# A change to a kernel

A Trainium2 kernel in Tile. Each change is traced through the code before it is run; then its result is given, and at the end why.

## The inputs

From the reference program:

~~~python
D_MODEL = 1024
BATCH = 1
SEQ = 256
DEPTH = 2
GRID_W = 64
N_META = 16
HEAD_DIM = 64
ATTN_HEADS = 8
ATTN_KV_HEADS = 2
ATTN_GROUP = ATTN_HEADS // ATTN_KV_HEADS
ATTN_WIDTH = ATTN_HEADS * HEAD_DIM
ATTN_KV_WIDTH = ATTN_KV_HEADS * HEAD_DIM
NA_HEADS = 8
NA_WIDTH = NA_HEADS * HEAD_DIM
NA_KH_MAX = 8
NA_KW = 16
Q_BLOCK = 128
ROPE_THETA = 10000.0
EPS = 1e-6
IN_SPLITS = (ATTN_WIDTH, ATTN_KV_WIDTH, ATTN_KV_WIDTH, ATTN_WIDTH,
             NA_WIDTH, NA_WIDTH, NA_WIDTH, NA_WIDTH, D_MODEL, D_MODEL)
IN_COLS = ATTN_WIDTH * 2 + ATTN_KV_WIDTH * 2 + NA_WIDTH * 4 + D_MODEL * 2
N_A = DEPTH // 2
N_B = DEPTH - N_A
M_HEADS = 4
M_DQK = 128
M_DV = D_MODEL // M_HEADS
M_CHUNK = 64
M_SPLITS = [M_HEADS * M_DQK, 2 * M_HEADS * M_DQK, 2 * M_HEADS * M_DQK + M_HEADS * M_DV,
            2 * M_HEADS * M_DQK + 2 * M_HEADS * M_DV, 2 * M_HEADS * M_DQK + 2 * M_HEADS * M_DV + M_HEADS]
M_IN = 2 * M_HEADS * M_DQK + 2 * M_HEADS * M_DV + 2 * M_HEADS
A_HEADS = 8
def setup_inputs(seed=0):
    out = dict(first_inputs(seed))
    for name, value in second_inputs(seed + 1).items():
        if name != "x":
            out[name + "_2"] = value
    return out
def setup_inputs(seed=0):
    import zlib
    import numpy as np
    out = dict(_drawn_inputs(seed))
    spreads = {}
    factors = {'norm_g': 4.826,
     'q_norm_g': 8.0,
     'k_norm_g': 8.0,
     'na_rpb': 6.885,
     'a_h_norm_2': 4.104,
     'kv_norm_2': 8.0,
     'k_norm_2': 8.0,
     'b_norm_2': 8.0,
     'b_q_norm_2': 8.0,
     'f_conv_b_2': 5.003}
    for name, (base, spread) in spreads.items():
        noise = np.random.default_rng([zlib.crc32(name.encode()), seed]).standard_normal(out[name].shape)
        drawn = base * np.exp(spread * noise) if base else spread * noise
        out[name] = __import__('jax').numpy.asarray(drawn.astype(out[name].dtype))
    for name, factor in factors.items():
        out[name] = (out[name] * factor).astype(out[name].dtype)
    return out
~~~

## The kernel

This version passes the check below. Parts that the changes do not touch are left out, as marked.

~~~python
from contextlib import ExitStack
import concourse.bass as bass
import concourse.tile as tile
from concourse import mybir
from concourse._compat import with_exitstack
F32 = mybir.dt.float32
F32R = mybir.dt.float32r
AF = mybir.ActivationFunctionType
OP = mybir.AluOpType
AX = mybir.AxisListType.X
PSUM = bass.MemoryType.PSUM
D = 1024
KD = 8
NG = 256
NM = 16
NT = NG + NM
# ... lines 17 to 21 left out
RAW_BUFS = 5
RING = 4
UMAX = 1032
CHUNK = 1032
POOL_LO = 4
PRM = {}
# ... lines 28 to 34 left out
NPRM = _off
CST = {}
CSW = {"c0": 0, "c1": 0, "c2": 0}
for _s, _n, _w in (("c0", "ident", 128), ("c0", "tri", 128), ("c1", "blk", 2), ("c1", "cosA", NT), ("c1", "sinA", NT),
                   ("c1", "namask", 320), ("c2", "cosB", NG), ("c2", "sinB", NG), ("c2", "cmask", 384)):
    CST[_n] = (_s, CSW[_s], _w)
    CSW[_s] += _w
# ... lines 42 to 54 stand in the diff
    u += [("a_in", m) for m in (4, 0, 5, 1, 6, 2, 7, 3)]
    u += [("a_in", m) for m in range(16, 24)]
# ... lines 57 to 68 left out
def ucols(key):
    if key[0] == "a_xv":
        return 1032
    if key[0] == "down":
        return (8, 8, 6)[key[3]] * 128
    return 1024
# ... lines 75 to 85 left out
def body(ctx: ExitStack, tc: tile.TileContext, wall: bass.AP, xin: bass.AP, prm: bass.AP, cst: bass.AP,
         rpb: bass.AP, bgate: bass.AP, out: bass.AP, dbg=None):
    nc = tc.nc
    V, A, P_, T = nc.vector, nc.scalar, nc.gpsimd, nc.tensor
    ctx.enter_context(tc.manual_schedule())
    const = ctx.enter_context(tc.tile_pool(name="const", bufs=1))
    wraw = ctx.enter_context(tc.tile_pool(name="wraw", bufs=RAW_BUFS))
# ... lines 93 to 95 left out
    small = ctx.enter_context(tc.tile_pool(name="small", bufs=4))
    scr = ctx.enter_context(tc.tile_pool(name="scr", bufs=2))
# ... lines 98 to 100 left out
    live = []
# ... lines 102 to 117 left out
    def new_bank(tag):
        t = psum.tile([128, 512], F32, name="ps_" + tag, tag=tag, bufs=NB[tag])
        e = [t, False]
        out_banks[tag].append(e)
        return t
    def free(t):
        for q in out_banks.values():
            for e in q:
                if e[0] is t:
                    e[1] = True
                    return
        raise AssertionError
    def bank(tag="mm"):
        settle(lambda: avail(tag))
        return new_bank(tag)
    def bank_any(tags):
        settle(lambda: any(avail(t) for t in tags))
        return new_bank([t for t in tags if avail(t)][0])
# ... lines 136 to 141 left out
    UN = plan()
    CH = chunks(UN)
# ... lines 144 to 154 left out
    raw_t, split_t = {}, {}
    st = {"dma": 0, "hi": 0, "lo": 0, "use": 0, "n_up": 0}
    def dma_chunk():
        ci = st["dma"]
        if ci >= len(CH):
            return
        n = sum(ucols(u) for u in CH[ci])
        t = wraw.tile([128, CHUNK], F32, name="raw", tag="raw")
        nc.sync.dma_start(out=t[:, :n], in_=wall[ch_off[ci]:ch_off[ci] + 128 * n].rearrange("(p c) -> p c", p=128))
        raw_t[ci] = t
        st["dma"] += 1
    def hi_next():
        i = st["hi"]
        if i >= len(UN):
            return
        u = UN[i]
        ci, p, _ = chunk_of[u]
# ... lines 172 to 178 stand in the diff
        i = st["lo"]
        if i >= len(UN):
            return
        u = UN[i]
        ci, p, last = chunk_of[u]
        n = ucols(u)
# ... lines 185 to 192 stand in the diff
            del raw_t[ci]
            dma_chunk()
    def take(key):
        i = st["use"]
# ... lines 197 to 207 left out
    prm_sb = const.tile([128, NPRM], F32, name="prm_sb")
    def C(name):
        s_, o_, w_ = CST[name]
        return cst_sb[s_][:, o_:o_ + w_]
    def G(name, i=0):
        o_, _ = PRM[name]
# ... lines 214 to 232 stand in the diff
    bg_sb = const.tile([128, 8], F32, name="bg_sb")
    P_.dma_start(out=bg_sb, in_=bass.AP(tensor=bgate.tensor, offset=bgate.offset, ap=[[0, 128], [1, 8]]))
    ones = const.tile([128, 2], F32, name="ones")
    P_.memset(ones, 1.0)
    mhalf = const.tile([128, 8], F32, name="mhalf")
    P_.memset(mhalf, -0.5)
    ident = C("ident")
    def mm3(ps, hi, lo, c0, x, n, start, stop):
        settle(lambda: x.ready)
        h_ = hi[:, c0:c0 + 128]
# ... lines 243 to 245 left out
    def hi_of(dst, s, gain=None, imm=1.0):
        if gain is not None:
            A.activation(dst, s, AF.Identity, scale=gain)
        else:
            A.activation(dst, s, AF.Copy, scale=imm)
    def lo_of(dst, hi, s, gain=None, imm=1.0):
        if gain is not None:
            V.scalar_tensor_tensor(dst, s, gain, hi.bitcast(F32), op0=OP.mult, op1=OP.subtract)
        elif imm == 1.0:
            V.tensor_sub(dst, s, hi.bitcast(F32))
        else:
            V.scalar_tensor_tensor(dst, s, imm, hi.bitcast(F32), op0=OP.mult, op1=OP.subtract)
    class Stat:
# ... lines 259 to 269 stand in the diff
    def tok_tiles(n):
        return [0, 128, 144] if n == NT else [0, 128]
    class Norm:
        ready = False
    def stat_mm(ps, acc, tt):
        for j, t0 in enumerate(tt):
            T.matmul(ps[:, 2 * j:2 * j + 2], lhsT=acc[:, t0:t0 + 128], rhs=ones, start=(j == 0), stop=True,
                     skip_group_check=True)
    def col(ps, nt):
        return ps[:, 0:2 * nt].rearrange("p (a b) -> p a b", b=2)[:, :, 0]
# ... lines 280 to 289 stand in the diff
        yield
        R.ms = small.tile([128, 3], F32, name="ms", tag="ms")
        V.tensor_scalar(R.ms[:, :nt], col(ps, nt), 1.0 / D, EPS, op0=OP.mult, op1=OP.add)
        free(ps)
        R.rc = small.tile([128, 3], F32, name="rc", tag="rc", bufs=2)
        P_.tensor_tensor(R.rc[:, :nt], R.ms[:, :nt], mhalf[:, :nt], op=OP.pow)
        yield
        ps = yield from gbank("t")
        bcast_mm(ps, R.rc, tt)
        yield
        R.rb = act.tile([128, NT], F32, name="rb", tag="rb", bufs=1)
# ... lines 301 to 309 stand in the diff
        first = group > 1
        i = 0
        while i < len(keys):
            g = keys[i:i + (group if first else 1)]
            w, pss = {}, {}
            cut = K - defer if first else K
            for k_ in g:
                w[k_] = take(k_)
                pss[k_] = bank("mm")
                for k in range(cut):
                    mm3(pss[k_], *w[k_], 128 * k, xs[k], nfun(k_), k == 0, k == K - 1)
                slot()
            if first:
                for k_ in g:
                    for k in range(cut, K):
                        mm3(pss[k_], *w[k_], 128 * k, xs[k], nfun(k_), k == 0, k == K - 1)
                    slot()
            for k_ in g:
                live.append(evac(k_, pss[k_]))
            i += len(g)
            first = False
    def launch(gens, every=1):
        for g in gens:
            live.append(g)
            for _ in range(every):
                yield
    with ExitStack() as b1:
        p1 = b1.enter_context(tc.tile_pool(name="p1", bufs=1))
        p2 = b1.enter_context(tc.tile_pool(name="p2", bufs=2))
        load_cst(p1, "c1")
# ... lines 340 to 345 stand in the diff
                    off = (l * 4 + r) * 32 * RPB_W + RPB_PAD - 16 - 8 * hf
                    nc.sync.dma_start(
                        out=bm[hf][32 * r:32 * r + 32].rearrange("p h i c -> p (h i) c")[:, :, 0:40],
                        in_=bass.AP(tensor=rpb.tensor, offset=rpb.offset + off, ap=[[1, 32], [RPB_W, 32], [1, 40]]))
        def mask_bias():
            mk = C("namask").rearrange("p (a c) -> p a c", a=2)
            for h in range(8):
                for hf in range(2):
# ... lines 354 to 362 stand in the diff
            A.activation(sq[:, :n], ps[:, :n], AF.Square)
            free(ps)
            yield
            p = yield from gbank("t")
            for j, t0 in enumerate(tt):
                T.matmul(p[:, 2 * j:2 * j + 2], lhsT=sq[:, t0:t0 + 128], rhs=C("blk"), start=(j == 0), stop=True,
                         skip_group_check=True)
# ... lines 370 to 385 left out
            if q:
# ... lines 387 to 393 left out
                if n == NT:
                    pb = yield from gbank("t")
                    for hh in range(2):
                        T.matmul(pb[64 * hh:64 * hh + 64, 0:16], lhsT=rq[:, 4 + hh:5 + hh].to_broadcast([128, 64]),
                                 rhs=ident[:, 112:128], start=True, stop=True, skip_group_check=True)
                    yield
# ... lines 400 to 405 stand in the diff
            for j, t0 in enumerate(tt):
                for hh in range(2):
                    T.matmul(pb[64 * hh:64 * hh + 64, t0:t0 + 128],
                             lhsT=rq[:, 2 * j + hh:2 * j + hh + 1].to_broadcast([128, 64]), rhs=ident,
                             start=True, stop=True, skip_group_check=True)
            yield
            ka, k2, kl = k
# ... lines 413 to 418 stand in the diff
                A.copy(k2[kv][s_], ka[s_])
                A.copy(k2[kv][64 - 64 * kv:128 - 64 * kv], ka[s_])
            yield
            for kv in range(2):
                s_ = slice(64 * kv, 64 * kv + 64)
                V.tensor_sub(kl[s_], ka[s_], k2[kv][s_].bitcast(F32))
# ... lines 425 to 445 stand in the diff
                    yield
                R.e1 = small.tile([128, 3], F32, name="e1", tag="e1", bufs=2)
# ... lines 448 to 459 left out
            qs = [[p1.tile([128, NT], F32R, name=f"qs{t}_{kv}", tag=f"qs{2 * t + kv}")[:, :NG] for kv in range(2)] for t in range(4)]
            rqs = [p1.tile([128, 6], F32, name=f"rqs{t}") for t in range(4)]
            qam = p1.tile([128, 64], F32, name="qam") if not last else None
# ... lines 463 to 471 stand in the diff
                z = p2.tile([128, NT], F32, name="z", tag="z")
                V.tensor_mul(z[:, :nq], ps[:, :nq], R.rb[:, :nq])
# ... lines 474 to 477 left out
                V.scalar_tensor_tensor(dst[:, :nq], th[:, :nq], 1.0, z[:, :nq], op0=OP.add, op1=OP.mult)
                done.add(key)
# ... lines 480 to 490 stand in the diff
            def evac(key, ps):
# ... lines 492 to 511 left out
                        vm_ = small.tile([128, 16], F32, name="om", tag="om")
# ... lines 513 to 528 left out
                elif m < 14:
                    t = m - 10
                    for hf in range(2):
                        V.scalar_tensor_tensor(
                            qb[t][:, hf].rearrange("p (r c) -> p r c", r=4),
                            ps[:, 0:256].rearrange("p (r c) -> p r c", r=4)[:, :, 32 * hf:32 * hf + 32][:, :, ::-1], 0.125,
# ... lines 535 to 565 stand in the diff
                    free(ps)
# ... lines 567 to 574 stand in the diff
                    V.scalar_tensor_tensor(to, po[:, 0:256], 0.5, sv[:, 0:256], op0=OP.mult, op1=OP.mult)
# ... lines 576 to 582 left out
                free(po)
                hi_of(x.hi[:, 0:256], to)
                yield
# ... lines 586 to 598 stand in the diff
                    yield
                p = yield from gbank("s")
                T.matmul(p[0:64, :NT], lhsT=qam[0:64, :], rhs=ka[0:64, :], start=True, stop=True)
                T.matmul(p[64:128, 0:NG], lhsT=qam[64:128, :], rhs=ka[64:128, 16:NT], start=True, stop=True,
                         skip_group_check=True)
                T.matmul(p[64:128, NG:NT], lhsT=qam[64:128, :], rhs=ka[64:128, 0:16], start=False, stop=True,
                         skip_group_check=True)
                yield
                nmx = small.tile([128, 2], F32, name="nmx", tag="nmx")
                V.tensor_reduce(nmx[:, 0:1], p[:, :NT], AX, OP.max, negate=True)
                pt = p2.tile([128, 2 * NT], F32, name="ptg", tag="ptp0", bufs=2)[:, :NT]
# ... lines 610 to 613 left out
                rs = small.tile([128, 2], F32, name="rs", tag="rs")
                V.reciprocal(rs[:, 0:1], sm[:, 0:1])
                V.tensor_scalar(pt, pt, rs[:, 0:1], None, op0=OP.mult)
                tp = yield from gbank("t")
                for kt in range(2):
# ... lines 619 to 625 stand in the diff
                po = yield from gbank("t")
                for kt in range(3):
                    kk = 128 if kt < 2 else 16
                    for kv in range(2):
                        c_ = slice(64 * kv, 64 * kv + 64)
                        T.matmul(po[64 * kv:64 * kv + 64, 0:64], lhsT=vt[:, kt, c_] if kt < 2 else vtn[:, c_],
                                 rhs=ptT[0:kk, 128 * kt + 64 * kv:128 * kt + 64 * kv + 64],
                                 start=(kt == 0), stop=(kt == 2))
# ... lines 634 to 640 stand in the diff
                def score(kv):
                    q = qs[t][kv]
                    ps = []
                    for j in range(2):
                        p = yield from gbank("s")
                        c = slice(128 * j, 128 * j + 128)
                        s_ = slice(64 * kv, 64 * kv + 64)
# ... lines 648 to 657 left out
                    nb = small.tile([128, 2], F32, name="nmx", tag="nmx")
# ... lines 659 to 665 left out
                    rs = small.tile([128, 2], F32, name="rs", tag="rs")
# ... lines 667 to 670 left out
                def tr(kv):
                    tp = yield from gbank("t")
                    for kt in range(2):
                        for j in range(2):
                            c0 = (NT + 16) * kv + 128 * kt
# ... lines 676 to 682 stand in the diff
                ps0 = yield from score(0)
# ... lines 684 to 713 left out
            def na_meta():
# ... lines 715 to 717 left out
                for t in range(4):
                    T.matmul(p[32 * t:32 * t + 32, 0:16], lhsT=qbd[t],
                             rhs=kb[t][:, 0].rearrange("p (i c) -> p i c", i=4)[:, :, 40:44], start=True, stop=True,
                             tile_position=(0, 32 * t))
# ... lines 722 to 728 stand in the diff
                A.activation(pv, p[:, 0:16].rearrange("p (i c) -> p i c", i=4), AF.Exp, bias=nmx[:, 0:1],
# ... lines 730 to 732 left out
                rs = small.tile([128, 2], F32, name="rs", tag="rs")
                V.reciprocal(rs[:, 0:1], sm[:, 0:1])
                V.tensor_scalar(pv, pv, rs[:, 0:1], None, op0=OP.mult)
                tp = yield from gbank("t")
# ... lines 737 to 743 stand in the diff
                po = yield from gbank("t")
                for t in range(4):
                    for kt in range(2):
                        kk = 128 if kt == 0 else 48
                        for hh in range(2):
                            c0 = 128 * kt + 32 * t + 16 * hh
                            T.matmul(po[64 * hh:64 * hh + 64, 16 * t:16 * t + 16],
                                     lhsT=vn[t][0:kk, 2 * kt, 64 * hh:64 * hh + 64], rhs=ptT[0:kk, c0:c0 + 16],
                                     start=(t == 0 and kt == 0), stop=(kt == 1), skip_group_check=True)
# ... lines 753 to 759 stand in the diff
                s_ = slice(64 * hh, 64 * hh + 64)
                ps = yield from gbank("s")
                for hf in range(2):
                    T.matmul(ps[:, 256 * hf:256 * hf + 176], lhsT=qb[t][s_, hf], rhs=kb[t][s_, hf], start=(hf == 0),
                             stop=True, skip_group_check=True)
# ... lines 765 to 810 stand in the diff
                yield from finish_o(po, sb[t], ob[t], 0, True, None)
            def attn():
                if not last:
# ... lines 814 to 825 left out
                sb.extend(p1.tile([128, NT], F32, name=f"sb{t}", tag=f"sa{t}") for t in range(4))
# ... lines 827 to 829 left out
                for t in range(4):
                    for hh in range(2):
                        while not done >= {10 + t, 14 + t, 18 + t}:
# ... lines 833 to 846 stand in the diff
            xm = [X(k) for k in range(KD)]
# ... lines 848 to 904 left out
    N = NG
# ... lines 906 to 918 left out
    with ExitStack() as b2:
        q1 = b2.enter_context(tc.tile_pool(name="q1", bufs=1))
# ... lines 921 to 929 left out
        R = Norm()
        fl = set()
# ... lines 932 to 937 stand in the diff
            for j in range(2):
                T.matmul(ps[:, 8 + 2 * j:10 + 2 * j], lhsT=stat2.acc[:, tt[j]:tt[j] + 128], rhs=ones, start=False,
                         stop=True, skip_group_check=True)
# ... lines 941 to 949 left out
            R.rc = small.tile([128, 3], F32, name="rc", tag="rc", bufs=2)
# ... lines 951 to 964 left out
            for m in range(8):
                P_.tensor_mul(H[m][:, :N], H[m][:, :N], rb1)
                yield
# ... lines 968 to 977 stand in the diff
                for j in range(3):
                    c = slice(W3 * j, W3 * j + W3)
                    T.matmul(pss[i][j][:, :W3], lhsT=xh, rhs=hi[:, c], start=(k == 0), stop=False)
                    T.matmul(pss[i][j][:, :W3], lhsT=xh, rhs=lo[:, c], start=False, stop=False)
                for j in range(3):
                    c = slice(W3 * j, W3 * j + W3)
                    T.matmul(pss[i][j][:, :W3], lhsT=xl, rhs=hi[:, c], start=False, stop=(k == 7))
            slot()
        settle(lambda: R.ready)
# ... lines 987 to 1002 stand in the diff
        EB = q1.tile([128, 4, 384], F32, name="EB")
# ... lines 1004 to 1007 left out
        def gates():
            f = gt[:, :, 4:8]
            ig = gt[:, :, 0:4]
            mk = lambda nm: q1.tile([128, 2, 4], F32, name=nm)
            af = mk("g_af")
# ... lines 1013 to 1019 stand in the diff
            z = mk("g_z")
# ... lines 1021 to 1035 stand in the diff
            T.matmul(ps[:, 4:8], lhsT=tri, rhs=lf[:, 1], start=False, stop=True, skip_group_check=True)
            yield
            B = mk("g_B")
# ... lines 1039 to 1096 left out
        def mhead(h):
# ... lines 1098 to 1157 left out
            free(tp)
            yield
            for d_ in range(2):
# ... lines 1161 to 1168 stand in the diff
        stat = Stat("a")
        settle(lambda: "x0" in fl)
        proj([("a_out", m) for m in range(8)], xy, lambda k_: N, residual([xs], stat, ["fn0"]), defer=2)
# ... lines 1172 to 1174 left out
    def ffn(l, xs, stat, finish):
        with ExitStack() as fs:
            f1 = fs.enter_context(tc.tile_pool(name=f"f1_{l}", bufs=1))
# ... lines 1178 to 1182 left out
                def __init__(self, j):
                    self.hi = f1.tile([128, N], F32R, name=f"gh{j}")
                    self.lo = f1.tile([128, N], F32R, name=f"gl{j}")
                    self.ready = False
            gx = [GX(j) for j in range(KF)]
            R = norm(stat, N)
# ... lines 1189 to 1255 left out
    stat = nstat
    if dbg:
        dbg("F0", [H[m][:, :N] for m in range(8)])
    with ExitStack() as b3:
# ... lines 1260 to 1262 left out
        R = norm(stat, N)
# ... lines 1264 to 1334 left out
            nmx = small.tile([128, 2], F32, name="nmx", tag="nmx")
# ... lines 1336 to 1341 left out
            rs = small.tile([128, 2], F32, name="rs", tag="rs")
# ... lines 1343 to 1380 left out
        xo = [X(k) for k in range(8)]
# ... lines 1382 to 1398 left out
        xs = [X(k) for k in range(KD)]
        stat = Stat("a")
# ... lines 1401 to 1417 left out
        s_, o_, w_ = CST[n]
# ... lines 1419 to 1438 left out
    mk = np.full((128, 2, 4, 40), -1e30, f)
    for p in range(128):
        for hf in range(2):
# ... lines 1442 to 1460 left out
def _layout(inp):
    import numpy as np
    f = np.float32
    I = {k: np.asarray(v) for k, v in inp.items()}
# ... lines 1465 to 1509 left out
    CH = chunks(plan())
    wall = np.empty(128 * sum(ucols(u) for c in CH for u in c), f)
# ... lines 1512 to 1521 left out
    xin = np.ascontiguousarray(x.T.reshape(8, 128, NT))
    prm = np.empty((128, NPRM), f)
    def put(n, v):
        o_, w_ = PRM[n]
# ... lines 1526 to 1548 left out
def kernel(**inputs):
# ... lines 1550 to 1556 left out
    for name in ("wall", "xin", "prm", "cst", "rpb", "bgate"):
        a = lay[name]
        arrays[f"in_{name}_dram"] = a
        args.append(nc.dram_tensor(f"in_{name}_dram", a.shape, mybir.dt.from_np(a.dtype), kind="ExternalInput").ap())
    args.append(nc.dram_tensor("out_0_dram", (8, 128, NG), F32, kind="ExternalOutput").ap())
# ... lines 1562 to 1566 left out
~~~

## The check

Each version is built for the chip and then run in the instruction-level simulator with its race detector on. The run must end, and the outputs must be finite and agree with the reference within bounds. A version can fail by a data race, a semaphore race, a deadlock, NaN or inf, wrong values, a read of memory that it has not written, or a refusal by the build. The simulator fills memory that was never written with NaN and refuses most reads of bytes that still belong to an earlier tile. Tile gives a tile its slot at its first write; tiles of one tag take their slots in the order in which the code first writes them, while other ready work may be reordered; a deadlock over slots is found when the kernel is built.

## Change 1, to the kernel above

~~~diff
--- before.py
+++ after.py
@@ -42,13 +42,14 @@
 CSO = {"c0": 0, "c1": CSW["c0"], "c2": CSW["c0"] + CSW["c1"]}
 NCST = sum(CSW.values())
 RPB_W = 80
+LATE = [26, 27, 28, 29, 22, 23, 24, 25] + list(range(30, 42))
 RPB_PAD = 24
 def plan():
     u = []
     for l in range(2):
         u += [("w_in", l, m) for m in (4, 5, 0, 1, 2, 3, 6, 7, 8, 9)]
         u += [("w_in", l, m) for m in range(10, 22)]
-        u += [("w_in", l, m) for m in range(22, 42)]
+        u += [("w_in", l, m) for m in LATE]
         u += [("w_oo", l, m) for m in range(8)]
         u += [("w_out", l, m) for m in range(8)]
     u += [("a_xv", k) for k in range(8)]
@@ -172,7 +173,8 @@
         n = ucols(u)
         hi = whi.tile([128, UMAX], F32R, name="whi", tag="whi")
         r = raw_t[ci][:, p:p + n]
-        A.copy(hi[:, :n], r)
+        if i:
+            A.copy(hi[:, :n], r)
         split_t[u] = [hi, None, r]
         st["hi"] += 1
     def lo_next():
@@ -185,8 +187,9 @@
         hi, _, r = split_t[u]
         lo = wlo.tile([128, UMAX], F32R, name="wlo", tag="wlo")
         st["n_up"] += u[0] == "up"
-        e = P_ if u[0] == "up" and st["n_up"] % POOL_LO == 0 else V
-        e.tensor_sub(lo[:, :n], r, hi[:, :n].bitcast(F32))
+        e = P_ if i == 1 or (u[0] == "up" and st["n_up"] % POOL_LO == 0) else V
+        if i:
+            e.tensor_sub(lo[:, :n], r, hi[:, :n].bitcast(F32))
         split_t[u] = [hi, lo]
         st["lo"] += 1
         if last:
@@ -214,19 +217,41 @@
         return prm_sb[:, o_ + i:o_ + i + 1]
     H = {}
     class X:
-        def __init__(self, k):
+        def __init__(self, k, left=1):
             self.hi = act.tile([128, NT], F32R, name="xh", tag=f"xh{k}", bufs=2)
             self.lo = act.tile([128, NT], F32R, name="xl", tag=f"xl{k}", bufs=2)
-            self.ready = False
+            self.left = left
+        @property
+        def ready(self):
+            return self.left == 0
+        @ready.setter
+        def ready(self, v):
+            self.left -= 1
     for m in range(KD):
         H[m] = act.tile([128, NT], F32, name="h", tag=f"h{m}", bufs=1)
+    warm = scr.tile([128, NT], F32, name="warm", tag="sq")[:, :256]
+    V.memset(warm, 0.0)
+    A.activation(warm[:, 0:2], warm[:, 0:2], AF.Tanh)
+    wps = new_bank("t")
+    for _ in range(4):
+        T.matmul(wps[:, 0:256], lhsT=warm[:, 0:128], rhs=warm, start=True, stop=True)
+    free(wps)
+    CUT = 256
+    t0_ = wraw.tile([128, CHUNK], F32, name="raw", tag="raw")
+    raw_t[0] = t0_
+    w0 = wall[0:128 * ucols(UN[0])].rearrange("(p c) -> p c", p=128)
+    nc.sync.dma_start(out=t0_[:, :CUT], in_=w0[:, :CUT])
+    P_.dma_start(out=prm_sb[:, 0:8], in_=prm[:, 0:8])
     nc.sync.dma_start(out=H[0], in_=xin[0])
-    nc.sync.dma_start(out=prm_sb, in_=prm)
+    nc.sync.dma_start(out=H[1], in_=xin[1])
+    nc.sync.dma_start(out=t0_[:, CUT:1024], in_=w0[:, CUT:1024])
+    st["dma"] = 1
+    nc.sync.dma_start(out=H[2], in_=xin[2])
+    nc.sync.dma_start(out=H[3], in_=xin[3])
     dma_chunk()
-    for m in range(1, KD):
+    for m in range(4, KD):
         nc.sync.dma_start(out=H[m], in_=xin[m])
-        if m == 3:
-            dma_chunk()
+    nc.sync.dma_start(out=prm_sb[:, 8:NPRM], in_=prm[:, 8:NPRM])
     load_cst(const, "c0")
     for _ in range(RAW_BUFS - 2):
         dma_chunk()
@@ -259,11 +284,11 @@
         def __init__(self, name, need=8):
             self.acc = act.tile([128, NT], F32, name="acc", tag="acc_" + name, bufs=1)
             self.n = 0
-        def add(self, src, n, eng=None):
+        def add(self, src, n, eng=None, tmp=None):
             if self.n == 0:
                 A.activation(self.acc[:, :n], src, AF.Square)
             else:
-                sq = scr.tile([128, NT], F32, name="sq", tag="sq")
+                sq = tmp or scr.tile([128, NT], F32, name="sq", tag="sq")
                 A.activation(sq[:, :n], src, AF.Square)
                 (eng or P_).tensor_add(self.acc[:, :n], self.acc[:, :n], sq[:, :n])
             self.n += 1
@@ -280,10 +305,12 @@
     def bcast_mm(ps, c, tt):
         for j, t0 in enumerate(tt):
             T.transpose(ps[:, t0:t0 + 128], c[:, j:j + 1].to_broadcast([128, 128]), ident)
-    def rnorm(R, stat, n):
+    def rnorm(R, stat, n, delay=0):
         tt = tok_tiles(n)
         nt = len(tt)
         while stat.n < 8:
+            yield
+        for _ in range(delay):
             yield
         ps = yield from gbank("t")
         stat_mm(ps, stat.acc, tt)
@@ -301,9 +328,9 @@
         V.tensor_copy(R.rb[:, :n], ps[:, :n])
         free(ps)
         R.ready = True
-    def norm(stat, n):
+    def norm(stat, n, delay=0):
         R = Norm()
-        live.append(rnorm(R, stat, n))
+        live.append(rnorm(R, stat, n, delay))
         return R
     def proj(keys, xs, nfun, evac, group=2, defer=1):
         K = len(xs)
@@ -340,6 +367,21 @@
         bm = [p1.tile([128, 8, 4, 44], F32, name=f"bm{hf}") for hf in range(2)]
         for hf in range(2):
             P_.memset(bm[hf], 0.0)
+        PW = 368
+        pna = [p1.tile([128, PW], F32, name=f"pna{i}") for i in range(3)]
+        vgs = [p1.tile([128, PW], F32, name=f"vg{i}") for i in range(2)]
+        for t_ in pna + vgs:
+            P_.memset(t_[:, 176:192], 0.0)
+        ptz = [p1.tile([112, 256], F32, name=f"ptz{i}") for i in range(3)]
+        for t_ in ptz:
+            P_.memset(t_, 0.0)
+        npna = [0]
+        def halves(t_):
+            return [t_[:, 192 * hf:192 * hf + 176] for hf in range(2)]
+        def tr_halves(tp, t_):
+            for hf in range(2):
+                T.transpose(tp[:, 128 * hf:128 * hf + 128], t_[:, 240 * hf:240 * hf + 128], ident)
+            T.transpose(tp[0:112, 256:384], t_[:, 128:240], ident)
         def load_bias(l):
             for r in range(4):
                 for hf in range(2):
@@ -354,9 +396,13 @@
                     v = bm[hf][:, h, :, 0:40]
                     P_.tensor_tensor(v, v, mk[:, hf].rearrange("p (i c) -> p i c", i=4), op=OP.add)
                     yield
+        n_ug = [0]
         def rope_norm(key, ps, n, gcol, R, done, q=None, k=None):
             tt = tok_tiles(n)
             nt = len(tt)
+            while n_ug[0] == 3:
+                yield
+            n_ug[0] += 1
             ug = p2.tile([128, NT], F32, name="ug", tag="ug", bufs=3)
             A.activation(ug[:, :n], ps[:, :n], AF.Identity, scale=gcol)
             sq = scr.tile([128, NT], F32, name="sqh", tag="sqh", bufs=2)
@@ -400,6 +446,7 @@
                     V.tensor_mul(q["qam"], ug[:, NG:NT], pb[:, 0:16])
                     free(pb)
                     done.add(("m", key))
+                n_ug[0] -= 1
                 return
             yield
             pb = yield from gbank("t")
@@ -413,6 +460,7 @@
             V.tensor_mul(ka[0:64], ug[0:64], pb[0:64, :NT])
             V.tensor_mul(ka[64:128, 16:NT], ug[64:128, 0:NG], pb[64:128, 0:NG])
             V.tensor_mul(ka[64:128, 0:16], ug[64:128, NG:NT], pb[64:128, NG:NT])
+            n_ug[0] -= 1
             free(pb)
             for kv in range(2):
                 s_ = slice(64 * kv, 64 * kv + 64)
@@ -425,21 +473,34 @@
             done.add(key)
         xs = [X(k) for k in range(KD)]
         stat = Stat("a")
+        hi_next()
+        lo_next()
+        h0_, l0_ = split_t[UN[0]]
+        def part0(c):
+            A.copy(h0_[:, c], t0_[:, c])
+            V.tensor_sub(l0_[:, c], t0_[:, c], h0_[:, c].bitcast(F32))
+        part0(slice(0, CUT))
         for k in range(KD):
             hi_of(xs[k].hi, H[k], gain=G("ng0", k))
             lo_of(xs[k].lo, xs[k].hi, H[k], gain=G("ng0", k))
             xs[k].ready = True
             if k == 1:
+                part0(slice(CUT, 1024))
+            if k == 3:
                 hi_next()
                 lo_next()
-                hi_next()
-                lo_next()
-        for k in range(KD):
-            stat.add(H[k], NT, eng=V)
+        def first_stats(stat):
+            for k in range(KD):
+                stat.add(H[k], NT, eng=V if k >= 5 else None, tmp=p1.tile([128, NT], F32, name=f"sq{k}", tag=f"ta{k}"))
+                if k == 3:
+                    yield
+        fs_ = first_stats(stat)
+        next(fs_)
+        live.append(fs_)
         for l in range(2):
             last = l == 1
             nq = NG if last else NT
-            R = norm(stat, NT)
+            R = norm(stat, NT, 1 if l else 2)
             done = set()
             def eps_cols():
                 while not R.ready:
@@ -463,9 +524,12 @@
             sa = [p1.tile([128, NT], F32, name=f"sa{t}", tag=f"sa{t}") for t in range(4)]
             qb = [p1.tile([128, 2, 128], F32, name=f"qb{t}") for t in range(4)]
             qbd = [p1.tile([128, 32], F32, name=f"qbd{t}") for t in range(4)] if not last else None
+            if not last:
+                for t in range(4):
+                    P_.memset(qbd[t], 0.0)
             kb = [p1.tile([128, 2, 176], F32, name=f"kb{t}") for t in range(4)]
-            vn = [p1.tile([128, 4, 128], F32, name=f"vn{t}") for t in range(4)]
-            ta = [p1.tile([128, NT], F32, name=f"ta{m}") for m in range(8)]
+            vn = [p1.tile([128, 3, 128], F32, name=f"vn{t}") for t in range(4)]
+            ta = {}
             tb = {}
             sb = []
             def silu2(key, ps, dst):
@@ -480,11 +544,11 @@
             def gather(dst, ps):
                 rb = R.rb
                 for hf in range(2):
-                    V.tensor_mul(dst[:, hf].rearrange("p (i c) -> p i c", i=4)[:, :, 0:40],
+                    V.tensor_mul(dst[hf].rearrange("p (i c) -> p i c", i=4)[:, :, 0:40],
                                  ps[:, 0:256].rearrange("p (i c) -> p i c", i=4)[:, :, 24 * hf:24 * hf + 40],
                                  rb[:, 0:256].rearrange("p (i c) -> p i c", i=4)[:, :, 24 * hf:24 * hf + 40])
                 for hf in range(2):
-                    V.tensor_mul(dst[:, hf].rearrange("p (i c) -> p i c", i=4)[:, :, 40:44],
+                    V.tensor_mul(dst[hf].rearrange("p (i c) -> p i c", i=4)[:, :, 40:44],
                                  ps[:, 256:272].rearrange("p (i c) -> p i c", i=4),
                                  rb[:, 256:272].rearrange("p (i c) -> p i c", i=4))
                 free(ps)
@@ -535,31 +599,29 @@
                             rb[:, 0:256].rearrange("p (r c) -> p r c", r=4)[:, :, 32 * hf:32 * hf + 32][:, :, ::-1],
                             op0=OP.mult, op1=OP.mult)
                     if not last:
-                        P_.memset(qbd[t], 0.0)
                         for hh in range(2):
                             s_ = slice(64 * hh, 64 * hh + 64)
                             V.scalar_tensor_tensor(qbd[t][s_, 16 * hh:16 * hh + 16], ps[s_, 256:272], 0.125,
                                                    rb[s_, 256:272], op0=OP.mult, op1=OP.mult)
                     free(ps)
                 elif m < 18:
-                    gather(kb[m - 14], ps)
+                    gather([kb[m - 14][:, hf] for hf in range(2)], ps)
                 elif m < 22:
                     t = m - 18
-                    vg = p2.tile([128, 2, 176], F32, name="vg", tag="vg")
-                    gather(vg, ps)
+                    vg = vgs[t % 2]
+                    gather(halves(vg), ps)
                     p = yield from gbank("t")
-                    for hf in range(2):
-                        T.transpose(p[:, 128 * hf:128 * hf + 128], vg[:, hf, 0:128], ident)
-                    for hf in range(2):
-                        T.transpose(p[0:48, 256 + 128 * hf:384 + 128 * hf], vg[:, hf, 128:176], ident)
+                    tr_halves(p, vg)
                     yield
                     A.copy(vn[t][:, 0:2, :], p[:, 0:256].rearrange("p (a b) -> p a b", a=2))
-                    V.tensor_copy(vn[t][0:48, 2:4, :], p[0:48, 256:512].rearrange("p (a b) -> p a b", a=2))
+                    V.tensor_copy(vn[t][0:112, 2, :], p[0:112, 256:384])
                     free(p)
                 elif m < 26:
                     yield from silu2(m, ps, sb[m - 22])
                 else:
-                    if m >= 34:
+                    if m < 34:
+                        ta[m - 26] = p1.tile([128, NT], F32, name=f"ta{m - 26}", tag=f"ta{m - 26}")
+                    else:
                         tb[m - 34] = p1.tile([128, NT], F32R, name=f"tb{m - 34}", tag=f"qs{m - 34}").bitcast(F32)
                     dst = ta[m - 26] if m < 34 else tb[m - 34]
                     V.tensor_mul(dst[:, :nq], ps[:, :nq], rb[:, :nq])
@@ -567,8 +629,8 @@
                     A.activation(dst[:, :nq], dst[:, :nq], AF.Tanh, scale=0.5)
                 done.add(m)
             nfun1 = lambda key: NT if (key[2] in (4, 5) or 14 <= key[2] < 22) else nq
-            oa = [X(t) for t in range(4)]
-            ob = [X(4 + t) for t in range(4)]
+            oa = [X(t, 1 if last else 2) for t in range(4)]
+            ob = [X(4 + t, 1 if last else 2) for t in range(4)]
             def finish_o(po, sv, x, j, view, sview):
                 to = p2.tile([128, NG], F32, name="to", tag="to")
                 if view is None:
@@ -586,13 +648,18 @@
                 lo_of(x.lo[:, 0:256], x.hi[:, 0:256], to)
                 x.ready = True
             def meta_o(po, sv, xo):
+                om = small.tile([128, 64], F32, name="omm", tag="omm", bufs=2)
                 for t in range(4):
-                    om = small.tile([128, 16], F32, name="om", tag="om")
-                    V.scalar_tensor_tensor(om, po[:, 16 * t:16 * t + 16], 0.5, sv[t][:, 256:272],
-                                           op0=OP.mult, op1=OP.mult)
-                    hi_of(xo[t].hi[:, 256:272], om)
-                    lo_of(xo[t].lo[:, 256:272], xo[t].hi[:, 256:272], om)
+                    V.scalar_tensor_tensor(om[:, 16 * t:16 * t + 16], po[:, 16 * t:16 * t + 16], 0.5,
+                                           sv[t][:, 256:272], op0=OP.mult, op1=OP.mult)
                 free(po)
+                yield
+                for t in range(4):
+                    hi_of(xo[t].hi[:, 256:272], om[:, 16 * t:16 * t + 16])
+                yield
+                for t in range(4):
+                    lo_of(xo[t].lo[:, 256:272], xo[t].hi[:, 256:272], om[:, 16 * t:16 * t + 16])
+                    xo[t].ready = True
             PT = {}
             def gqa_meta():
                 while not done >= {4, 5} | {("m", t) for t in range(4)}:
@@ -619,7 +686,7 @@
                     T.transpose(tp[:, 128 * kt:128 * kt + 128], pt[:, 128 * kt:128 * kt + 128], ident)
                 T.transpose(tp[0:16, 256:384], pt[:, 256:272], ident)
                 yield
-                ptT = p2.tile([128, 512], F32, name="ptT", tag="ptT", bufs=4)
+                ptT = p2.tile([128, 512], F32, name="ptT", tag="ptT", bufs=3)
                 A.copy(ptT[:, 0:256], tp[:, 0:256])
                 V.tensor_copy(ptT[0:16, 256:384], tp[0:16, 256:384])
                 free(tp)
@@ -634,7 +701,7 @@
                 yield
                 while not done >= {6, 7, 8, 9}:
                     yield
-                meta_o(po, sa, oa)
+                yield from meta_o(po, sa, oa)
             def gqa_pair(t):
                 pts = [p2.tile([128, 2 * NT], F32, name=f"ptp{j}", tag=f"ptp{j}", bufs=2) for j in range(2)]
                 sms, ptTs = {}, {}
@@ -676,7 +743,7 @@
                             T.transpose(tp[:, 256 * kt + 128 * j:256 * kt + 128 * j + 128], pts[j][:, c0:c0 + 128], ident)
                     return tp
                 def evac_t(kv, tp):
-                    ptT = p2.tile([128, 512], F32, name="ptT", tag="ptT", bufs=4)
+                    ptT = p2.tile([128, 512], F32, name="ptT", tag="ptT", bufs=3)
                     A.copy(ptT, tp)
                     free(tp)
                     ptTs[kv] = ptT
@@ -722,7 +789,7 @@
                 yield
                 nmx = small.tile([128, 2], F32, name="nmx", tag="nmx")
                 V.tensor_reduce(nmx[:, 0:1], p[:, 0:16], AX, OP.max, negate=True)
-                pt = p2.tile([128, 176], F32, name="pt", tag="pt", bufs=6)
+                pt = p2.tile([128, 2 * NT], F32, name="ptm", tag="ptp1", bufs=2)[:, :176]
                 P_.memset(pt, 0.0)
                 pv = pt[:, 0:176].rearrange("p (i c) -> p i c", i=4)[:, :, 40:44]
                 sm = small.tile([128, 2], F32, name="sm", tag="sm")
@@ -737,7 +804,7 @@
                 T.transpose(tp[:, 0:128], pt[:, 0:128], ident)
                 T.transpose(tp[0:48, 128:256], pt[:, 128:176], ident)
                 yield
-                ptT = p2.tile([128, 512], F32, name="ptT", tag="ptT", bufs=4)
+                ptT = p2.tile([128, 512], F32, name="ptT", tag="ptT", bufs=3)
                 V.tensor_copy(ptT[:, 0:128], tp[:, 0:128])
                 V.tensor_copy(ptT[0:48, 128:256], tp[0:48, 128:256])
                 free(tp)
@@ -753,7 +820,7 @@
                 yield
                 while not done >= {22, 23, 24, 25}:
                     yield
-                meta_o(po, sb, ob)
+                yield from meta_o(po, sb, ob)
             def na_head(t, hh):
                 while not done >= {10 + t, 14 + t, 18 + t}:
                     yield
@@ -765,46 +832,48 @@
                 yield
                 mx = small.tile([128, 2], F32, name="mx", tag="mx")
                 sm = small.tile([128, 2], F32, name="sm", tag="sm")
-                pts = []
+                pt_ = pna[npna[0] % 3]
+                npna[0] += 1
+                pts = halves(pt_)
                 for hf in range(2):
-                    pt = p2.tile([128, 176], F32, name="pt", tag="pt", bufs=6)
-                    V.tensor_tensor_reduce(pt[:, :176], ps[:, 256 * hf:256 * hf + 176],
+                    V.tensor_tensor_reduce(pts[hf], ps[:, 256 * hf:256 * hf + 176],
                                            bm[hf][:, 2 * t + hh].rearrange("p i c -> p (i c)"), 1.0, -3.0e38,
                                            OP.add, OP.max, mx[:, hf:hf + 1])
-                    pts.append(pt)
                 free(ps)
                 nmx = small.tile([128, 2], F32, name="nmx", tag="nmx")
                 V.tensor_scalar(nmx, mx, -1.0, None, op0=OP.mult)
                 for hf in range(2):
-                    A.activation(pts[hf][:, :176], pts[hf][:, :176], AF.Exp, bias=nmx[:, hf:hf + 1],
+                    A.activation(pts[hf], pts[hf], AF.Exp, bias=nmx[:, hf:hf + 1],
                                  accum_out=sm[:, hf:hf + 1])
                 yield
                 rs = small.tile([128, 2], F32, name="rs", tag="rs")
                 V.reciprocal(rs, sm)
                 for hf in range(2):
-                    V.tensor_scalar(pts[hf][:, :176], pts[hf][:, :176], rs[:, hf:hf + 1], None, op0=OP.mult)
+                    V.tensor_scalar(pts[hf], pts[hf], rs[:, hf:hf + 1], None, op0=OP.mult)
                 tp = yield from gbank("t")
+                tr_halves(tp, pt_)
+                yield
+                if hh == 0:
+                    PT[t] = p2.tile([128, 512], F32, name="ptT", tag="ptT", bufs=3)
+                ptT = PT[t][:, 256 * hh:256 * hh + 256]
+                pz = ptz[(2 * t + hh) % 3]
                 for hf in range(2):
-                    T.transpose(tp[:, 128 * hf:128 * hf + 128], pts[hf][:, 0:128], ident)
-                for hf in range(2):
-                    T.transpose(tp[0:48, 256 + 128 * hf:384 + 128 * hf], pts[hf][:, 128:176], ident)
-                yield
-                ptT = p2.tile([128, 512], F32, name="ptT", tag="ptT", bufs=4)
-                A.copy(ptT[:, 0:256], tp[:, 0:256])
-                V.tensor_copy(ptT[0:48, 256:512], tp[0:48, 256:512])
+                    s_ = slice(64 * hf, 64 * hf + 48)
+                    V.tensor_copy(pz[s_, 128 * hf:128 * hf + 128], tp[s_, 256:384])
+                A.copy(ptT, tp[:, 0:256])
                 free(tp)
-                PT[t, hh] = ptT
+                PT[t, hh] = ptT, pz
                 if hh == 0:
                     return
                 po = yield from gbank("t")
+                for h_ in range(2):
+                    T.matmul(po[64 * h_:64 * h_ + 64, 0:256], lhsT=vn[t][0:112, 2, 64 * h_:64 * h_ + 64], rhs=PT[t, h_][1],
+                             start=True, stop=False, skip_group_check=True)
                 for hf in range(2):
-                    for kt in range(2):
-                        kk = 128 if kt == 0 else 48
-                        for h_ in range(2):
-                            T.matmul(po[64 * h_:64 * h_ + 64, 128 * hf:128 * hf + 128],
-                                     lhsT=vn[t][0:kk, 2 * kt + hf, 64 * h_:64 * h_ + 64],
-                                     rhs=PT[t, h_][0:kk, 256 * kt + 128 * hf:256 * kt + 128 * hf + 128],
-                                     start=(kt == 0 and hf == 0), stop=(kt == 1), skip_group_check=True)
+                    for h_ in range(2):
+                        c_ = slice(128 * hf, 128 * hf + 128)
+                        T.matmul(po[64 * h_:64 * h_ + 64, c_], lhsT=vn[t][:, hf, 64 * h_:64 * h_ + 64],
+                                 rhs=PT[t, h_][0][:, c_], start=False, stop=True, skip_group_check=True)
                 yield
                 while 22 + t not in done:
                     yield
@@ -833,14 +902,15 @@
                             yield
                         live.append(na_head(t, hh))
                         yield
-            proj([("w_in", l, m) for m in (4, 5, 0, 1, 2, 3, 6, 7, 8, 9)], xs, nfun1, evac)
+            proj([("w_in", l, m) for m in (4, 5, 0, 1, 2, 3, 6, 7, 8, 9)], xs, nfun1, evac, group=1 + l)
             live.append(attn())
             if not last:
                 load_bias(l)
             live.append(mask_bias())
             proj([("w_in", l, m) for m in range(10, 22)], xs, nfun1, evac, group=1)
+            proj([("w_in", l, m) for m in LATE[:4]], xs, nfun1, evac, group=1)
             settle(lambda: len(sb) == 4)
-            proj([("w_in", l, m) for m in range(22, 42)], xs, nfun1, evac, group=1)
+            proj([("w_in", l, m) for m in LATE[4:]], xs, nfun1, evac, group=1)
             settle(lambda: all(o_.ready for o_ in ob))
             if not last:
                 load_bias(1)
@@ -932,6 +1002,7 @@
         def first_norm():
             while stat.n < 8 or stat2.n < 8:
                 yield
+            yield
             tt = tok_tiles(N)
             ps = yield from gbank("t")
             stat_mm(ps, stat.acc, tt)
@@ -968,10 +1039,11 @@
             fl.add("x0")
         live.append(first_norm())
         W3 = 344
-        pss = [[bank("mm") if 3 * i + j < 3 else None for j in range(3)] for i in range(2)]
-        pss[1] = [bank("s"), bank("s"), bank("t")]
+        pss = [[bank("s"), bank("s"), bank("t")], None]
         for k in range(8):
             hi, lo = take(("a_xv", k))
+            if k == 0:
+                pss[1] = [bank("mm"), bank("mm"), bank("t")]
             settle(lambda: xs[k].ready)
             for i in range(2):
                 xh, xl = xs[k].hi[:, 128 * i:128 * i + 128], xs[k].lo[:, 128 * i:128 * i + 128]
@@ -987,16 +1059,14 @@
         rc = R.rc
         for i in range(2):
             V.scalar_tensor_tensor(gt[:, i], pss[i][2][:, 336:344], rc[:, i:i + 1], bg_sb, op0=OP.mult, op1=OP.add)
+        def evac_v(i):
             for h in range(4):
                 a, b = 256 * h, 256 * h + 256
                 while a < b:
                     j = a // W3
                     e = min(b, W3 * j + W3)
                     d_, s_ = vx[i][:, h, a - 256 * h:e - 256 * h], pss[i][j][:, a - W3 * j:e - W3 * j]
-                    if i == 0:
-                        A.activation(d_, s_, AF.Copy, scale=rc[:, i:i + 1])
-                    else:
-                        V.tensor_scalar(d_, s_, rc[:, i:i + 1], None, op0=OP.mult)
+                    A.activation(d_, s_, AF.Copy, scale=rc[:, i:i + 1])
                     a = e
             for j in range(3):
                 free(pss[i][j])
@@ -1013,7 +1083,7 @@
             V.scalar_tensor_tensor(af, f, -1.0, f, op0=OP.mult, op1=OP.max)
             y = mk("g_y")
             A.activation(y, af, AF.Exp, scale=-1.0)
-            yield
+            evac_v(1)
             d = mk("g_d")
             V.tensor_scalar(d, y, 2.0, None, op0=OP.add)
             V.reciprocal(d, d)
@@ -1021,15 +1091,24 @@
             V.tensor_mul(z, y, d)
             z2 = mk("g_z2")
             V.tensor_mul(z2, z, z)
-            p = mk("g_p")
-            V.tensor_scalar(p, z2, 1.0 / 17, None, op0=OP.mult)
-            for n_ in (15, 13, 11, 9, 7, 5, 3):
-                V.scalar_tensor_tensor(p, p, 1.0 / n_, z2, op0=OP.add, op1=OP.mult)
-            V.scalar_tensor_tensor(p, p, 1.0, z, op0=OP.add, op1=OP.mult)
+            w = mk("g_w")
+            V.tensor_mul(w, z2, z2)
             lf = mk("g_lf")
             V.tensor_scalar(lf, f, 0.0, None, op0=OP.min)
+            p, o_ = mk("g_p"), mk("g_o")
+            V.tensor_scalar(p, w, 1.0 / 17, None, op0=OP.mult)
+            V.tensor_scalar(o_, w, 1.0 / 15, None, op0=OP.mult)
+            for n_ in (13, 9):
+                V.scalar_tensor_tensor(p, p, 1.0 / n_, w, op0=OP.add, op1=OP.mult)
+                V.scalar_tensor_tensor(o_, o_, 1.0 / (n_ - 2), w, op0=OP.add, op1=OP.mult)
+            V.scalar_tensor_tensor(p, p, 1.0 / 5, w, op0=OP.add, op1=OP.mult)
+            V.scalar_tensor_tensor(o_, o_, 1.0 / 3, z2, op0=OP.add, op1=OP.mult)
+            V.scalar_tensor_tensor(p, p, 1.0, o_, op0=OP.add, op1=OP.add)
+            V.tensor_mul(p, p, z)
             V.scalar_tensor_tensor(lf, p, -2.0, lf, op0=OP.mult, op1=OP.add)
             tri = C("tri")
+            yield
+            evac_v(0)
             ps = yield from gbank("t")
             T.matmul(ps[:, 0:4], lhsT=tri, rhs=lf[:, 0], start=True, stop=True, skip_group_check=True)
             T.matmul(ps[:, 4:8], lhsT=onesq, rhs=lf[:, 0], start=False, stop=False, skip_group_check=True)
@@ -1161,8 +1240,10 @@
                 m = 2 * h + d_
                 lo_of(xy[m].lo[:, :N], xy[m].hi[:, :N], ys[d_], imm=0.5)
                 xy[m].ready = True
-        live.append(gates())
-        live.append(launch([mhead(h) for h in range(4)], 2))
+        g_ = gates()
+        next(g_)
+        live.append(g_)
+        live.append(launch([mhead(h) for h in range(4)], 1))
         proj([("a_in", m) for m in (4, 0, 5, 1, 6, 2, 7, 3)], xs, lambda k_: N, ev_qk, group=1)
         proj([("a_in", m) for m in range(16, 24)], xs, lambda k_: N, ev_qk, group=1)
         xs = [X(k) for k in range(KD)]
~~~

### Trace

1. Hunks, in order.
- `LATE` reorders units 22..41 in `plan()`: 26-29, then 22-25, then 30-41.
- `hi_next`/`lo_next` skip the writes of unit 0; unit 1's subtraction moves to Pool.
- `X` counts `left`.
- The prologue gains `warm`, one "t" bank, split DMAs into `t0_` and a split `prm`.
- `Stat.add` takes `tmp`; `rnorm` takes `delay`.
- Fixed buffers `pna` (3), `vgs` (2) and `ptz` (3) replace the tags `pt` and `vg`.
- `n_ug` gates `ug`. `part0` and `first_stats` are new. `qbd` is zeroed earlier.
- `vn` shrinks to three blocks and `ta` is allocated lazily.
- `meta_o` becomes a generator, and tag `ptT` drops from 4 to 3 slots.
- `na_head` is rewritten, and the projection calls change.
- The second part swaps banks for `pss`, adds `evac_v`, splits the series and changes the `mhead` launch.

2. Weight order. `take` follows `UN`, built from `plan()`. The calls are 4,5,0..9, then 10..21, `LATE[:4]`, `LATE[4:]`, which is exactly the plan order. `_layout` also builds `wall` from `chunks(plan())`, so host and kernel move together.

3. Unit 0. `ucols(UN[0])` is 1024 and `CHUNK` is 1032, so chunk 0 holds one unit. `t0_[:, :CUT]` and `t0_[:, CUT:1024]` cover columns 0..1023, and `w0` starts at 0. `st["dma"] = 1` is set before the next `dma_chunk()`. Raw tiles outstanding are 0, 1 and three more: five, equal to `RAW_BUFS`.
`lo_next()` for i=0 deletes `raw_t[0]` and calls `dma_chunk()` for chunk 5 before `part0` is written. Does chunk 5 overwrite `t0_`? Its slot comes at its first write and needs the release of `t0_`, which depends on every accessor, `part0` included. Can that wait cycle? The DMA waits on the sync queue; `part0` runs on Scalar and Vector and needs `t0_`, while `hi_of` in front of it needs H[0], H[1] and `prm_sb`. Those transfers were all issued earlier. No cycle results.

4. First writes in that scheme. `h0_` and `l0_` get columns 0:256 before the loop and 256:1024 at k==1. Unit 1 is split at k==3, so tag order stays 0 then 1, and all 1024 columns are written before `proj` takes them. `tensor_sub` on Pool reads only SBUF, which is legal.

5. Warm-up. `V.memset(warm, 0.0)` covers all 256 columns that the matmuls read. The PSUM result is never read and the bank is freed. `prm[:, 0:8]` and `8:NPRM` partition the table.

6. `X.ready`. A second set on an `X` with left=1 would give -1, which never counts as ready. Visible setters: the input loop, once per k; `finish_o`, once; `meta_o`, once; `xy[m]`, once per m. In layer 0, oa and ob have left=2, matched by `finish_o` plus `meta_o`. In layer 1 they have left=1, and the visible guards build the meta pieces only when `not last`. The residual setters and the GQA call of `finish_o` are left out; this count rests on the printed lines.

7. `meta_o`. Four 16-column writes fill `om` 0:64 before the reads. Both callers use `yield from`. `free(po)` follows the last read of po.

8. The packed layout. `halves` gives columns 0:176 and 192:368; the gap 176:192 is zeroed once and no later write reaches it. `tr_halves` reads 0:128, 240:368 and 128:240. The middle block transposes to rows 0..47 = half 0 keys 128..175, rows 48..63 = gap, rows 64..111 = half 1 keys 0..47. Block 1 is half 1 keys 48..175. V and probabilities use the same map, so key orders agree.
`pz` receives rows 0:48 in columns 0:128 and rows 64:112 in columns 128:256; everything else stays zero from the full memset. Each buffer always writes those same two regions. The K=112 matmul therefore adds only the matching half. Rows 48..63 multiply 0 by 0, since `vgs` has a zero gap too, so no NaN enters. Start partitions 0 and 64 are legal.

9. Accumulation. The two `start=True` matmuls cover columns 0:256 on partitions 0:64 and 64:128. The PSUM page of the Trainium skill says `first_mm` clears the bits of the bank only in the quadrants written, so the second leaves the first's bits alone. The four `start=False` matmuls then add. `na_meta` reads `vn[t][0:kk, 2 * kt]`: block 0, then rows 0:48 of block 2, which are half 0's tail. It still fits a three-block `vn`.

10. Fixed rotation without pool protection. Head n+3 writes the same `pna` as head n. If it were traced before head n's transposes, the values would be wrong. Head n writes, yields once, then needs a "t" bank. Projections 26-29 now precede 22-25, and `po` is held until `22 + t` is done, so "t" banks could stay held longer. Filling up needs `na_meta` and two pairs parked on `po`, then four more heads past their scores. Heads start only after `sb` exists, and the code needs a settle on `len(sb) == 4` even after 29. That makes the pile-up unlikely, though `slot` and `NB` are left out. `ptz`: head 3 reuses buffer 0, which `po` of t=0 reads; head 1 frees `tp` and asks for `po` in the same step, two launches ahead. `vgs` alternates with one transpose stage between gather and reuse.

11. `PT[t]` is created by hh=0 and used by hh=1; the live order puts hh=0 first. `ptT` with three slots: a NA pair now takes one tile instead of two, while a GQA pair takes two. The middle of `gqa_pair` is left out; one pair plus the first tile of the next fits.

12. `n_ug` rises once per `ug` and falls on both exits. `ta` tags are shared with the squares: sq1..sq7 are read by the adds, long before the `ta` writes. `tmp` for k=0 is never written nor read. The `na_meta` tile under `ptp1` is memset over its 176 columns before use.

13. Space: added 4416+2944+3072 = 10432 bytes. Removed: pt 4224, vg 2816, ptT 2048, vn 2048 = 11136. The total shrinks.

14. Second part. `pss` now holds two "t" banks while `first_norm` needs "t" too. `NB` and the point where `R.ready` is set are left out. The stat bank needs a third slot, and the scale `rc` exists before any broadcast. `evac_v(1)` runs in `next(g_)` and `evac_v(0)` one step later, before that generator's own `gbank("t")`.

15. Series. p becomes w/5 + w²/9 + w³/13 + w⁴/17. o_ becomes z2(1/3 + w/7 + w²/11 + w³/15). With w = z2² the sum 1+p+o_ equals the old polynomial, then is multiplied by z. Every operand is written first.

16. Weighing. No certain fault follows from the printed lines. Remaining risks are a stall over "t" banks or `ptT` slots, and an overwritten `pna`. The riskiest new access is the K=112 read of `pz` and of `vn` block 2; it is closed by `P_.memset(t_, 0.0)` and `P_.memset(t_[:, 176:192], 0.0)`. The forecast is that the version passes.

Verdict before the run: it passes the check (chance of passing: 70 in 100).

### Result

The version passed the check.

## Why change 1 passed

A near version deadlocked:

~~~text
DeadlockException: Deadlock detected!
Tile ug_563 (needed by I-564, InstActivation from kernel.py::404) is waiting for a slot of tag 'ug' (without tag= or offset=, a tile's tag is its name) of pool 'p2' (bufs=3); all of that tag's slots are held by ug_398, ug_446, ug_507.
Tile raw_632 (needed by I-633, InstDMACopy from kernel.py::165) is waiting for a slot of tag 'raw' (without tag= or offset=, a tile's tag is its name) of pool 'wraw' (bufs=5); all of that tag's slots are held by raw_367, raw_406, raw_454, raw_515, raw_571.
If the tiles on a line above must be live at the same time, raise bufs= for their tag or give some of them another tag.
[cut]
~~~

From that version to this one (the hunks that bear on the fault; 6 others are left out):

~~~diff
--- before.py
+++ after.py
@@ -398,7 +397,11 @@
                     P_.tensor_tensor(v, v, mk[:, hf].rearrange("p (i c) -> p i c", i=4), op=OP.add)
                     yield
+        n_ug = [0]
         def rope_norm(key, ps, n, gcol, R, done, q=None, k=None):
             tt = tok_tiles(n)
             nt = len(tt)
+            while n_ug[0] == 3:
+                yield
+            n_ug[0] += 1
             ug = p2.tile([128, NT], F32, name="ug", tag="ug", bufs=3)
             A.activation(ug[:, :n], ps[:, :n], AF.Identity, scale=gcol)
@@ -444,4 +447,5 @@
                     free(pb)
                     done.add(("m", key))
+                n_ug[0] -= 1
                 return
             yield
@@ -457,4 +461,5 @@
             V.tensor_mul(ka[64:128, 16:NT], ug[64:128, 0:NG], pb[64:128, 0:NG])
             V.tensor_mul(ka[64:128, 0:16], ug[64:128, NG:NT], pb[64:128, NG:NT])
+            n_ug[0] -= 1
             free(pb)
             for kv in range(2):
@@ -482,13 +487,15 @@
             if k == 1:
                 part0(slice(CUT, 1024))
-            if k == 4:
+            if k == 3:
                 hi_next()
                 lo_next()
         def first_stats(stat):
             for k in range(KD):
-                stat.add(H[k], NT, eng=V)
+                stat.add(H[k], NT, eng=V if k >= 5 else None, tmp=p1.tile([128, NT], F32, name=f"sq{k}", tag=f"ta{k}"))
                 if k == 3:
                     yield
-        live.append(first_stats(stat))
+        fs_ = first_stats(stat)
+        next(fs_)
+        live.append(fs_)
         for l in range(2):
             last = l == 1
@@ -894,5 +903,5 @@
                         live.append(na_head(t, hh))
                         yield
-            proj([("w_in", l, m) for m in (4, 5, 0, 1, 2, 3, 6, 7, 8, 9)], xs, nfun1, evac)
+            proj([("w_in", l, m) for m in (4, 5, 0, 1, 2, 3, 6, 7, 8, 9)], xs, nfun1, evac, group=1 + l)
             live.append(attn())
             if not last:
~~~

The easiest place to break is `ug`, with `bufs=3`. In layer 0 each `rope_norm` writes one `ug` early and reads it last in its final products. Those products come only after further yields and `gbank` calls. If a fourth piece writes `ug` before the code has emitted an older piece's last read, the write sits ahead of the read that would free its slot.

The near version's message shows this: `ug_563`, needed by an activation, waits while `ug_398`, `ug_446` and `ug_507` hold all three slots. `raw_632` is stuck too, with all five raw slots held; likely a consequence, since splitting new weights shares the blocked queues.

This version puts `while n_ug[0] == 3:` with a `yield` before the write. It lowers the count only after the last `ug` read, on the early `return` path and after the third `ka` product. A fourth piece therefore lets the older ones emit their reads first. The rule comes from the check's text (slot at first write, in code order) and from the message.

Two other differing lines likely ease the pressure: `next(fs_)` emits four squares before the projections, and `group=1 + l` makes layer 0's projection single. No run separates them from the gate. The kernel before the change had no gate; it emitted all eight statistics before the first projection, which likely protected it.

The trace in hindsight. The outcome was reached, but the decisive risk was barely weighed. Step 12 touches the right line ("rises once per `ug` and falls on both exits") but checks only the balance. It does not ask what a fourth piece would do without the gate, and step 16 ranks the K=112 read as riskiest instead. The 10432 and 11136 bytes of step 13 recount correctly, though the new `omm` tag (2 × 256 = 512 bytes) is missing; the sum stays below what was removed. Steps 6, 10, 11 and 14 leaned on left-out lines. The pass settles their doubts for the simulated schedule: the `left` counts, the `pna` rotation, three `ptT` slots and the "t" banks. It settles nothing about a chip.

To carry over. When a change delays statistics or normalisation under a manual schedule, count how many pieces can hold a pool tag at once; where they can exceed `bufs`, look for a cure, such as a gate before the first write beyond `bufs` that opens only after an older tile's last read, or, as the message puts it, a raised `bufs=` or another tag.
